# A change to a kernel

A Trainium2 kernel in raw Bass. Each change is traced through the code before it is run; then its result is given, and at the end why.

## The inputs

From the reference program:

~~~python
D_MODEL = 1024
BATCH = 1
SEQ = 2048
DEPTH = 1
CHUNK = 64
HEAD_DIM = 64
RMS_EPS = 1e-6
NEG_INF = -1e30
A_HEADS = 8
A_WIDTH = A_HEADS * HEAD_DIM
A_LEFT_CHUNKS = 8
A_BAND = (A_LEFT_CHUNKS + 1) * CHUNK
REL_CLIP = 256
REL_TABLE = 2 * REL_CLIP + 1
B_Q_HEADS = 8
B_KV_HEADS = 2
B_GROUP = B_Q_HEADS // B_KV_HEADS
B_WIDTH = B_Q_HEADS * HEAD_DIM
B_KV_WIDTH = B_KV_HEADS * HEAD_DIM
B_WINDOW = 128
B_WINDOW_CHUNKS = B_WINDOW // CHUNK
B_BAND = B_WINDOW_CHUNKS * CHUNK
N_BRANCHES = 2
IN_WIDTHS = (A_WIDTH, A_WIDTH, A_WIDTH, A_WIDTH,
             B_WIDTH, B_KV_WIDTH, B_KV_WIDTH, B_WIDTH,
             N_BRANCHES * D_MODEL)
IN_COLS = int(sum(IN_WIDTHS))
IN_SPLITS = [int(v) for v in np.cumsum(IN_WIDTHS)[:-1]]
ATTN_SCALE = HEAD_DIM ** -0.5
kernel_name = "hybrid_chunked_relbias_swa_sink_gated"
_drawn_inputs = setup_inputs
def setup_inputs(seed: int = 0) -> dict:
    key = jax.random.key(seed)
    ks = jax.random.split(key, 10)
    f32 = jnp.float32
    x = jax.random.normal(ks[0], (BATCH, SEQ, D_MODEL), f32)
    g_pre = 1.0 + 0.05 * jax.random.normal(ks[1], (DEPTH, D_MODEL), f32)
    w_in = jax.random.normal(ks[2], (DEPTH, D_MODEL, IN_COLS), f32) * D_MODEL ** -0.5
    rel_bias = 0.1 * jax.random.normal(ks[3], (DEPTH, A_HEADS, REL_TABLE), f32)
    sinks = 0.5 * jax.random.normal(ks[4], (DEPTH, B_Q_HEADS), f32)
    w_branch_a = jax.random.normal(ks[5], (DEPTH, A_WIDTH, D_MODEL), f32) * A_WIDTH ** -0.5
    w_branch_b = jax.random.normal(ks[6], (DEPTH, B_WIDTH, D_MODEL), f32) * B_WIDTH ** -0.5
    w_out = jax.random.normal(ks[7], (DEPTH, D_MODEL, D_MODEL), f32) * D_MODEL ** -0.5
    g_post = 1.0 + 0.05 * jax.random.normal(ks[8], (DEPTH, D_MODEL), f32)
    return {"x": x, "g_pre": g_pre, "w_in": w_in, "rel_bias": rel_bias, "sinks": sinks,
            "w_branch_a": w_branch_a, "w_branch_b": w_branch_b, "w_out": w_out,
            "g_post": g_post}
def setup_inputs(seed=0):
    import zlib
    import numpy as np
    out = dict(_drawn_inputs(seed))
    spreads = {}
    factors = {'rel_bias': 2.778, 'sinks': 4.803}
    for name, (base, spread) in spreads.items():
        noise = np.random.default_rng([zlib.crc32(name.encode()), seed]).standard_normal(out[name].shape)
        drawn = base * np.exp(spread * noise) if base else spread * noise
        out[name] = __import__('jax').numpy.asarray(drawn.astype(out[name].dtype))
    for name, factor in factors.items():
        out[name] = (out[name] * factor).astype(out[name].dtype)
    return out
~~~

## The kernel

This version passes the check below. Parts that the changes do not touch are left out, as marked.

~~~python
from contextlib import ExitStack
import concourse.bass as bass
from concourse import mybir
F32 = mybir.dt.float32
F32R = mybir.dt.float32r
ALU = mybir.AluOpType
ACT = mybir.ActivationFunctionType
AX = mybir.AxisListType
P = 128
D = 1024
KT = D // P
HD = 64
CHUNK = 64
NH = 8
HP = NH // 2
BLK = 512
TT = BLK // P
A_TILES = 5
A_KEYS = A_TILES * P
B_KEYS = 3 * CHUNK
REL = 513
REL_ROW = A_KEYS + P
REL_NEAR = REL_ROW - (A_KEYS - 1 - REL // 2)
EPS = 1e-6
# ... lines 25 to 31 stand in the diff
BANK_KB, BANK_VB = 4, 5
BANK_T = (7, 6)
BANK_H = (4, 5, 6, 7) * 2
# ... lines 35 to 43 stand in the diff
        count[slot] += n
        if first <= u < first + 2:
            return slot, count[slot]
    return count
FILLS = slot_fill(UNITS)
def build_block(nc, x, g_pre, w_in, rel_bias, sinks, w_branch_a, w_branch_b, w_out, g_post, out):
    S = x.shape[1]
    NB = S // BLK
    x_v = x.rearrange("a (b t p) d -> a b p t d", p=P, t=TT)[0]
# ... lines 53 to 59 stand in the diff
        def sb(name, shape, dt=F32):
            return ctx.enter_context(nc.sbuf_tensor(name, shape, dt))
        def sem(name):
            return ctx.enter_context(nc.semaphore(name))
        act_hi = sb("act_hi", [P, KT, BLK], F32R)
        act_lo = sb("act_lo", [P, KT, BLK], F32R)
        zx = sb("zx", [P, KT, BLK])
        x_rows = zx[:, :, :].rearrange("p k n -> p (k n)").rearrange("p (t d) -> p t d", t=TT)
# ... lines 68 to 91 stand in the diff
        sink = sb("sink", [P, 2, HP])
        nsink = sb("nsink", [P, 2, HP])
        rmax = sb("rmax", [P, 4])
        nmax = sb("nmax", [P, 4])
        rsum = sb("rsum", [P, 2, 4])
        rinv = sb("rinv", [P, 4])
        esink = sb("esink", [P, 2])
        ssx = sb("ssx", [P, TT])
# ... lines 100 to 105 left out
        ps = ctx.enter_context(nc.psum_tensor("ps", [P, 8, 512], F32))
        scores = [ps[:, 2 * j:2 * j + 2, :].rearrange("p b n -> p (b n)") for j in range(2)]
        hi_r, lo_r = m_parts[:, 0:KT, :], m_parts[:, KT:2 * KT, :]
        def cols(w, slot):
            return w[:, slot, :].rearrange("p (k c) -> p k c", k=KT)
        def rows(w, slot):
# ... lines 112 to 132 stand in the diff
        lo_ready = sem("lo_ready")
        unit_done = sem("unit_done")
        x_full = [sem(f"x_full{t}") for t in range(TT)]
# ... lines 136 to 140 left out
        turned = sem("turned")
        hT_hi = sem("hT_hi")
        hT_lo = sem("hT_lo")
        tanh_done = sem("tanh_done")
# ... lines 145 to 150 stand in the diff
        max_b = sem("max_b")
        nmax_b = sem("nmax_b")
        sink_arg = sem("sink_arg")
        exp_a = sem("exp_a")
        exp_b = sem("exp_b")
        exp_sink = sem("exp_sink")
        sum_b = sem("sum_b")
        inv_ready = sem("inv_ready")
        turn = [sem(f"turn{i}") for i in range(4)]
        pt_ready = [sem(f"pt_ready{i}") for i in range(4)]
        pv_done = sem("pv_done")
        y_ready = sem("y_ready")
        yt_done = sem("yt_done")
        yt_read = sem("yt_read")
        gate_read = sem("gate_read")
        yT_hi = sem("yT_hi")
        yT_lo = sem("yT_lo")
        merge_read = sem("merge_read")
        m_sum = sem("m_sum")
        m_hi = sem("m_hi")
        m_lo = sem("m_lo")
# ... lines 172 to 175 left out
        added = sem("added")
        res_full = sem("res_full")
        stored = sem("stored")
        ready = {n: sem(f"c_{n}") for n in ("dma", "ident0", "ident", "dist0", "dist1", "rel", "relrow", "relst",
# ... lines 180 to 182 left out
        def _(sp):
            def pair(slot, srcs, b, before):
                if before is not None:
                    sp.wait_ge(hi_ready, b * UNITS + before)
                    sp.wait_ge(lo_ready, b * UNITS + before)
                for dst, src in srcs(w_raw[:, slot, :]):
# ... lines 189 to 200 stand in the diff
                    sp.wait_ge(added, b * TT + t + 1)
                    sp.dma_start(out_v[b][:, t, :], out_rows[:, t, :]).then_inc(stored, 16)
            def body(b, first, last):
# ... lines 204 to 215 stand in the diff
                        sp.wait_ge(hi_ready, bb + (2 * slot - 2))
                        sp.wait_ge(lo_ready, bb + (2 * slot - 2))
                        sp.dma_start(w_raw[:, slot, :].rearrange("p (k c) -> p k c", k=KT),
                                     w_in_v[:, :, bass.ds(i * 512 + (C_G + 256 * slot), 256)]).then_inc(raw_full[slot], 16)
                for u0 in range(U_M, U_O, 4):
# ... lines 221 to 223 left out
                    if u0 == U_M and not last:
                        sp.wait_ge(yT_hi, b * KT + KT)
                        sp.wait_ge(yT_lo, b * KT + KT)
                        for t in range(TT):
                            sp.dma_start(x_rows[:, t, :], x_v[b + 1][:, t, :]).then_inc(x_full[t], 16)
# ... lines 229 to 238 stand in the diff
            sp.dma_start(pa[0:NH, 0, 0, 0:REL], rel_bias[0]).then_inc(ready["rel"], 16)
            with nc.allow_non_contiguous_dma(reason="1024 words, once"):
                sp.dma_start(gpre[:, :], g_pre[0].rearrange("(k p) -> p k", p=P)).then_inc(ready["dma"], 16)
            sp.dma_start(sink[:, :, :].rearrange("p j i -> p (j i)"), sinks[0:1, :].broadcast_to([P, NH])).then_inc(ready["dma"], 16)
            sp.dma_start(gpost[:, :], g_post[0:1, :].broadcast_to([P, D])).then_inc(ready["dma"], 16)
# ... lines 244 to 250 left out
        def _(pool):
# ... lines 252 to 258 left out
            pool.memset(mhalf[:, :], -0.5).then_inc(ready["mhalf"], 1)
            pool.memset(ident[:, :], 0.0).then_inc(ready["ident0"], 1)
            pool.wait_ge(ready["ident0"], 1)
            pool.affine_select(out=ident[:, :], in_=ident[:, :], compare_op=ALU.not_equal, fill=1.0, base=0,
                               pattern=[[-1, P]], channel_multiplier=1).then_inc(ready["ident"], 1)
# ... lines 264 to 276 stand in the diff
                                                (bias_a[HD:P, :, 0:CHUNK], MASKED),
                                                (dist_b[0:HD, 2 * CHUNK:B_KEYS], FAR),
                                                (dist_b[HD:P, 0:CHUNK], FAR)]):
                if n:
                    pool.wait_ge(ready["mask"], n)
# ... lines 282 to 288 left out
        def _(act):
            def split_hi(b, u, first, loop=0):
                slot, fill = slot_fill(u)
                act.wait_ge(raw_full[slot], b * (16 * FILLS[slot]) + loop * 16 + fill * 16)
                if not (first and u < 2):
                    act.wait_ge(unit_done, b * UNITS + loop * 4 + (u - 1))
                act.activation(part_unit(w_hi, u), raw_unit(u), ACT.Copy).then_inc(hi_ready, 1)
            def x_square(b, t, outs):
                act.wait_ge(x_full[t], b * 16 + 16)
                if outs is not None:
# ... lines 299 to 324 stand in the diff
                def step(i):
                    t, hp = divmod(i - 1, HP)
                    s = b * STEPS + i - 1
                    m = min(t + 1 if first else A_TILES, 4) * P
                    for j in range(2):
                        act.wait_ge(turn[j], s + 1)
# ... lines 331 to 336 stand in the diff
                            act.activation(y_a[:, k, :], zx[:, k, :], ACT.Copy).then_inc(yT_hi, 1)
                    act.wait_ge(unit_done, b * UNITS + (U_G + i))
                    if i == STEPS:
# ... lines 340 to 343 left out
                    act.activation(gates[:, i - 1, :], ps[:, BANK_G, :], ACT.Tanh, scale=0.5).then_inc(gate_read, 1)
                    if i < STEPS:
                        split_hi(b, U_G + i + 1, first)
                for u in range(U_G):
                    if U_ZA <= u < U_G:
# ... lines 349 to 357 stand in the diff
                    split_hi(b, U_M + c + 2, first)
                    act.wait_ge(m_sum, b * KT + c + 1)
                    act.activation(hi_r[:, c, :], pa[:, c % 2, 0, 0:BLK], ACT.Copy).then_inc(m_hi, 1)
                    if 2 <= c < 6 and not last:
                        x_square(b + 1, c - 2, None if first or c > 2 else b * (2 * TT))
                for u in range(U_O, UNITS):
# ... lines 364 to 372 left out
                    if u == U_O + 3:
                        for t in range(TT):
                            square(b, last, t, 0)
                    if u == U_O + 1 and not last:
# ... lines 377 to 384 stand in the diff
                n = half * TT + t
                act.wait_ge(unit_done, b * UNITS + (U_O + 4 + 4 * half))
                if n >= 2:
# ... lines 388 to 394 stand in the diff
            split_hi(0, 0, True)
            split_hi(0, 1, True)
            act.wait_ge(ready["dma"], 48)
# ... lines 398 to 404 left out
        def _(dve):
# ... lines 406 to 430 left out
                       .then_inc(hT_lo, 1)
            def add_rows(b, t):
                if t == 0:
# ... lines 434 to 440 stand in the diff
                    par = hp % 2
                    n = t + 1 if first else A_TILES
                    b0 = CHUNK if first and t == 0 else 0
# ... lines 444 to 460 stand in the diff
                    dve.wait_ge(nmax_b, s + 1)
                    dve.tensor_tensor(esink[:, :], sink[:, :, hp], nmax[:, 2:4], ALU.add).then_inc(sink_arg, 1)
                def values_of(t, hp):
                    s = b * STEPS + t * HP + hp
                    par = hp % 2
                    if not first:
                        dve.wait_ge(turn[2], s - STEPS + 1)
                        dve.tensor_copy(pa[:, par, :, 4 * P:5 * P],
# ... lines 469 to 486 stand in the diff
                    dve.wait_ge(exp_sink, s + 1)
                    dve.tensor_tensor(rsum[:, par, 2:4], rsum[:, par, 2:4], esink[:, :], ALU.add).then_inc(sum_b, 1)
                    dve.wait_ge(sum_b, s + 1)
                    dve.reciprocal(rinv[:, :], rsum[:, par, :]).then_inc(inv_ready, 1)
                def gate_y(t):
                    for br in range(2):
                        z_t = zx[:, br * HP:br * HP + HP, t * P:t * P + P]
                        dve.wait_ge(yt_done, b * (2 * TT) + (t * 2 + br + 1))
# ... lines 495 to 526 stand in the diff
                        dve.scalar_tensor_tensor(out=zx[:, n, :], in0=zx[:, n, :], scalar=1.0, in1=bank,
                                                 op0=ALU.add, op1=ALU.mult).then_inc(proj_read, 1)
                    split_lo(b, u + 2)
                    if u < TT and not first:
# ... lines 531 to 540 stand in the diff
                            dve.wait_ge(shifted, b * 4)
                        for t in range(TT):
                            dve.tensor_copy(v_a[:, TT + t, :], ps[:, BANK_VA[t], :]).then_inc(proj_read, 1)
# ... lines 544 to 553 left out
                for k in range(KT):
                    dve.wait_ge(yT_hi, b * KT + k + 1)
# ... lines 556 to 562 stand in the diff
                    dve.scalar_tensor_tensor(out=m, in0=gates[:, c, :], scalar=1.0, in1=ps[:, 2 * (c % 2), :],
                                             op0=ALU.add, op1=ALU.mult)
# ... lines 565 to 619 left out
            dve.tensor_copy(rel_row[:, 0:far], pa[0:NH, 0, 0, REL - 1:REL].broadcast_to([NH, far])).then_inc(ready["relrow"], 1)
            dve.tensor_copy(rel_row[:, far:REL_ROW], pa[0:NH, 0, 0, REL - REL_NEAR:REL][:, ::-1]).then_inc(ready["relrow"], 1)
# ... lines 622 to 629 left out
        def _(pe):
            def three(out_ap, lhs, rhs, start, stop):
                (lh, ll), (rh, rl) = lhs, rhs
                pe.matmul(out_ap, lh, rh, start=start, stop=False)
                pe.matmul(out_ap, lh, rl, start=False, stop=False)
                return pe.matmul(out_ap, ll, rh, start=False, stop=stop)
            def w_tile(slot, k):
                return cols(w_hi, slot)[:, k, :], cols(w_lo, slot)[:, k, :]
            def w_row(slot, k):
                return rows(w_hi, slot)[:, k, :], rows(w_lo, slot)[:, k, :]
            def a_cols(k):
                return act_hi[:, k, :], act_lo[:, k, :]
# ... lines 642 to 645 left out
            def a_tile(k, t):
                return act_hi[:, k, t * P:t * P + P], act_lo[:, k, t * P:t * P + P]
            def m_tile(k, t):
                return hi_r[:, k, t * P:t * P + P], lo_r[:, k, t * P:t * P + P]
            def turn_h(b, k):
# ... lines 651 to 653 left out
                for k in range(k, k + HP):
                    for t in range(TT):
                        m = pe.transpose(ps[:, BANK_H[k], t * P:t * P + P], x_rows[:, t, k * P:k * P + P], ident[:, :])
                    m.then_inc(turned, 1)
# ... lines 658 to 664 stand in the diff
                    for t in range(TT):
                        for i in range(2):
# ... lines 667 to 683 stand in the diff
                        m = three(ps[:, BANK_T[j], :], w_tile(j, k), a_cols(k), k == 0, k == KT - 1)
                    m.then_inc(unit_done, 1)
                with pe.Fori(0, (U_G - U_KA) // 2 - 1) as i:
                    for j in range(2):
                        pe.wait_ge(proj_read, b * 26 + i * 2 + (U_KA + j - 1))
# ... lines 689 to 693 left out
                def scores_of(t, hp):
                    s = b * STEPS + t * HP + hp
                    n = t + 1 if first else A_TILES
# ... lines 697 to 713 stand in the diff
                    s = b * STEPS + i - 1
                    par = hp % 2
                    n = t + 1 if first else A_TILES
                    whole = not (first and t == 0)
# ... lines 718 to 734 left out
                    pe.wait_ge(pt_ready[0], s + 1)
                    if n == A_TILES:
                        for j in range(2):
                            m = pe.transpose(ps[:, BANK_PT[0], j * P:j * P + P], pa[:, par, j, 4 * P:5 * P], ident[:, :])
# ... lines 739 to 750 stand in the diff
                        pe.wait_ge(y_ready, s)
                    v0 = TT + t - (n - 1)
                    if n == A_TILES:
                        pe.wait_ge(pt_ready[2], s - STEPS + 1)
                    for j in range(2):
                        for x in range(n):
                            pe.matmul(ps[:, BANK_Y, j * HD:j * HD + HD], pa[:, par, j, x * P:x * P + P],
# ... lines 758 to 769 stand in the diff
                    if i < STEPS:
                        m.then_inc(unit_done, 1)
                    if hp == HP - 1:
                        pe.wait_ge(y_ready, s + 1)
# ... lines 774 to 780 stand in the diff
                pe.wait_ge(proj_read, b * 26 + (U_G - 3))
                column_unit(b * UNITS + (U_G - 2), 0)
                scores_of(0, 0)
                pe.wait_ge(proj_read, b * 26 + (U_G - 2))
# ... lines 785 to 799 left out
                for u in range(U_O, UNITS):
                    half, i0 = (u - U_O) // 4, (u - U_O) % 4
# ... lines 802 to 826 left out
def kernel(**inputs):
    import numpy as _np
# ... lines 829 to 835 stand in the diff
        arrays[f"in_{name}"] = a
        args.append(nc.dram_tensor(f"in_{name}", a.shape, _mybir.dt.from_np(a.dtype), kind="ExternalInput").ap())
# ... lines 838 to 842 left out
~~~

## The check

Each version is built for the chip and then run in the instruction-level simulator with its race detector on. The run must end, and the outputs must be finite and agree with the reference within bounds. A version can fail by a data race, a semaphore race, a deadlock, NaN or inf, wrong values, a read of memory that it has not written, or a refusal by the build. The simulator fills memory that was never written with NaN and refuses most reads of bytes that still belong to an earlier tile. The race detector takes semaphore waits and drains, with what follows from them, as order. Queue order serves between TensorE's matmuls and transposes, except in the row-tile case below; on another engine it does not order a compute instruction's write after an earlier compute instruction's read, whatever the distance. It also counts as data races, when nothing orders them, two engines on one PSUM bank and 32-partition quadrant, reads included; two matmuls from different row tiles of one tiling mode into one bank and quadrant; and two Pool instructions in which different Q7 cores both read or both write the same 16 partitions, the cores being counted from each operand's start partition. A wait on an engine's compute instruction covers its earlier compute instructions. Most reads of SBUF or PSUM bytes last written under another tensor's name are refused, padding included.

## Change 1, to the kernel above

~~~diff
--- before.py
+++ after.py
@@ -25,7 +25,7 @@
 MASKED = -1e30
 FAR = 1e33
 C_QA, C_KA, C_VA, C_ZA, C_QB, C_KB, C_VB, C_ZB, C_G = 0, 512, 1024, 1536, 2048, 2560, 2688, 2816, 3328
-U_VA, U_KB, U_VB, U_KA, U_QA, U_QB, U_ZA, U_ZB, U_G, U_M, U_O, UNITS = 0, 4, 5, 6, 10, 14, 18, 22, 26, 42, 50, 58
+U_VA, U_VB, U_KB, U_KA, U_QA, U_QB, U_ZA, U_ZB, U_G, U_M, U_O, UNITS = 0, 4, 5, 6, 10, 14, 18, 22, 26, 42, 50, 58
 T_GROUPS = (C_KA, C_QA, C_QB, C_ZA, C_ZB)
 STEPS = TT * HP
 BANK_VA = (0, 1, 2, 3)
@@ -35,9 +35,9 @@
 BANK_PT = (4, 5)
 BANK_Y, BANK_G = 6, 7
 def slot_fill(u):
-    order = [(U_VA, 0, 1), (U_VA + 2, 1, 1), (U_KB, 0, 1)]
+    order = [(U_VA, 0, 1), (U_VA + 2, 1, 1), (U_VB, 0, 1)]
     for u0 in range(U_KA, UNITS, 4):
-        n = 2 if U_M <= u0 < U_O else 1
+        n = 3 if U_M <= u0 < U_O else 2 if U_QB <= u0 < U_ZA or U_ZB <= u0 < U_G else 1
         order += [(u0, 0, n), (u0 + 2, 1, n)]
     count = [0, 0]
     for first, slot, n in order:
@@ -53,7 +53,7 @@
     out_v = out.rearrange("a (b t p) d -> a b p t d", p=P, t=TT)[0]
     w_in_v = w_in[0].rearrange("(k p) c -> p k c", p=P)
     wa_v = w_branch_a[0].rearrange("(k p) c -> p k c", p=P)
-    wb_v = w_branch_b[0].rearrange("(k p) c -> p k c", p=P)
+    wb_v = w_branch_b[0].rearrange("(j k p) c -> j p k c", j=2, p=HD)
     w_out_v = w_out[0].rearrange("(k p) c -> p k c", p=P)
     rel_rows = nc.dram_tensor("rel_rows", (NH, P, REL_ROW), F32, kind="Internal").ap()
     with ExitStack() as ctx:
@@ -68,24 +68,25 @@
         gates_at = -(-nc.sbuf_base // 32) * 32
         gates = sb("gates", [P, 2 * KT, BLK])
         m_parts = nc.alloc_sbuf_tensor_at("m_parts", [P, 2 * KT, BLK], F32R, offset=gates_at)
+        q_parts = m_parts[:, 2 * KT - 2:2 * KT, :].rearrange("p a (x n) -> p (a x) n", n=P)\
+                                                  .rearrange("p (l j b) n -> p l j b n", l=2, j=2)
         q_at = -(-nc.sbuf_base // 32) * 32
         q = sb("q", [P, 2 * HP, BLK])
         y_a = nc.alloc_sbuf_tensor_at("y_a", [P, 2 * HP, BLK], F32R, offset=q_at)
         out_rows = q[:, :, :].rearrange("p k n -> p (k n)").rearrange("p (t d) -> p t d", t=TT)
-        k_a = sb("k_a", [P, HP, 2 * BLK])
+        k_a = sb("k_a", [P, NH, 2 * BLK], F32R)
         v_a = sb("v_a", [P, 2 * TT, NH * HD])
-        k_b = sb("k_b", [P, HD + BLK])
+        k_b = sb("k_b", [P, 2, HD + BLK], F32R)
         v_b = sb("v_b", [P, TT, 2 * HD])
-        v_bh = sb("v_bh", [P, TT + 1, 2 * HD])
+        v_bh = sb("v_bh", [P, TT + 1, HD])
         bias_a = sb("bias_a", [P, NH, A_KEYS])
         dist_b = sb("dist_b", [P, B_KEYS])
         w_raw = sb("w_raw", [P, 2, 2048])
         w_hi = sb("w_hi", [P, 2, 1024], F32R)
         w_lo = sb("w_lo", [P, 2, 1024], F32R)
         pa = sb("pa", [P, 2, 2, A_KEYS])
-        pb = sb("pb", [P, 2, 2, 2 * P])
-        y_rows = sb("y_rows", [P, 2 * NH * HD])
-        squares = sb("squares", [P, 1024])
+        pb = sb("pb", [P, 2, 2, B_KEYS])
+        squares = pa[:, :, 1, 0:BLK]
         gpost = sb("gpost", [P, D])
         gpre = sb("gpre", [P, KT])
         ident = sb("ident", [P, P])
@@ -112,21 +113,25 @@
             return w[:, slot, :].rearrange("p (k c) -> p k c", k=2)
         def as_f32(ap):
             return ap.bitcast(F32)
-        def res_rows(t):
-            return (pa[:, 0, :, :].rearrange("p j n -> p (j n)")[:, 0:D],
-                    pa[:, 1, :, :].rearrange("p j n -> p (j n)")[:, 0:D],
-                    pb[:, :, :, :].rearrange("p a j n -> p (a j n)"), y_rows[:, :])[t]
+        def b_thirds(par):
+            return pb[:, par, :, :].rearrange("p j n -> p (j n)").rearrange("p (a n) -> p a n", n=P)
         def raw_cols(slot, half):
             return w_raw[:, slot, :].rearrange("p (k c) -> p k c", k=KT)[:, :, half * P:half * P + P]
+        def of_heads(u):
+            return U_QB <= u < U_ZA or U_ZB <= u < U_G
         def raw_unit(u):
             slot, _ = slot_fill(u)
-            half = u % 2
-            if u < U_KB or u >= U_O:
+            half = 1 - u % 2 if u in (U_VB, U_KB) else u % 2
+            if u < U_VB or u >= U_O:
                 return w_raw[:, slot, half * 1024:half * 1024 + 1024]
+            if of_heads(u):
+                return w_raw[:, slot, :].rearrange("p (k j i d) -> p k j i d", j=2, i=2, d=HD)[:, :, :, half, :]
             return raw_cols(slot, half)
         def part_unit(w, u):
-            if u < U_KB or u >= U_O:
+            if u < U_VB or u >= U_O:
                 return w[:, u % 2, :]
+            if of_heads(u):
+                return w[:, u % 2, :].rearrange("p (k j d) -> p k j d", j=2, d=HD)
             return cols(w, u % 2)
         raw_full = [sem("raw_full0"), sem("raw_full1")]
         hi_ready = sem("hi_ready")
@@ -145,6 +150,11 @@
         proj_read = sem("proj_read")
         shifted = sem("shifted")
         qk_done = sem("qk_done")
+        v_staged = sem("v_staged")
+        v_turned = sem("v_turned")
+        k_hi = sem("k_hi")
+        q_hi = sem("q_hi")
+        q_lo = sem("q_lo")
         biased_b = sem("biased_b")
         nmax_a = sem("nmax_a")
         scores_read = sem("scores_read")
@@ -189,12 +199,19 @@
                     sp.dma_start(dst, src).then_inc(raw_full[slot], 16)
             def w_cols(c):
                 return lambda raw: [(raw.rearrange("p (k c) -> p k c", k=KT), w_in_v[:, :, c])]
+            def w_heads(c, h):
+                def srcs(raw):
+                    v = raw.rearrange("p (k j n) -> p k j n", k=KT, j=2)
+                    return [(v[:, :, j, :], w_in_v[:, :, c + (HP * j + h) * HD:c + (HP * j + h + 2) * HD])
+                            for j in range(2)]
+                return srcs
             def w_rows(src, k, c):
                 return lambda raw: [(raw.rearrange("p (k c) -> p k c", k=4), src[:, k:k + 4, c:c + 512])]
             def w_branches(c):
                 def srcs(raw):
                     v = raw.rearrange("p (k c) -> p k c", k=KT)
-                    return [(v[:, 0:4, :], wa_v[:, :, c]), (v[:, 4:8, :], wb_v[:, :, c])]
+                    return [(v[:, 0:4, :], wa_v[:, :, c])] + \
+                           [(v[HD * j:HD * j + HD, 4:8, :], wb_v[j][:, :, c]) for j in range(2)]
                 return srcs
             def store_rows(b):
                 for t in range(TT):
@@ -204,12 +221,23 @@
                 pair(0, w_rows(w_in_v, 0, C_VA), b, None if first else -2)
                 pair(1, w_rows(w_in_v, 4, C_VA), b, None if first else 0)
                 pair(0, w_cols(slice(C_KB, C_KB + 256)), b, U_VA + 2)
-                if not first:
+                if first:
+                    sp.wait_ge(ready["relrow"], 2)
+                    sp.dma_start(rel_rows, gates[0:NH, 0:2, :].rearrange("h a n -> h (a n)")[:, 0:REL_ROW]
+                                 .unsqueeze(1).broadcast_to([NH, P, REL_ROW])).then_inc(ready["relst"], 16)
+                else:
                     store_rows(b - 1)
                 for n, c in enumerate(T_GROUPS):
+                    if first and n == 1:
+                        sp.wait_ge(ready["relst"], 16)
+                        sp.dma_start(bias_a[:, :, :], bass.AP(
+                            tensor=rel_rows.tensor, offset=P - 1,
+                            ap=[[REL_ROW - 1, P], [P * REL_ROW, NH], [1, A_KEYS]])).then_inc(ready["bias"], 16)
                     u0 = U_KA + 4 * n
-                    pair(0, w_cols(slice(c, c + 256)), b, u0 - 2 if n else U_KA)
-                    pair(1, w_cols(slice(c + 256, c + 512)), b, u0 if n else U_KB)
+                    halves = [w_heads(c, 0), w_heads(c, 2)] if c in (C_QB, C_ZB) else \
+                             [w_cols(slice(c, c + 256)), w_cols(slice(c + 256, c + 512))]
+                    pair(0, halves[0], b, u0 - 2 if n else U_KA)
+                    pair(1, halves[1], b, u0 if n else U_VB)
                 with sp.Fori(0, 4) as i:
                     bb = b * UNITS + i * 4 + U_G
                     for slot in range(2):
@@ -229,10 +257,13 @@
                 for u0 in range(U_O, UNITS, 4):
                     for slot in range(2):
                         if u0 + 2 * slot == UNITS - 2:
-                            sp.wait_ge(m_lo, b * KT + KT)
-                            sp.wait_ge(m_hi, b * KT + KT)
+                            if last:
+                                sp.wait_ge(yT_hi, b * KT + KT)
+                                sp.wait_ge(yT_lo, b * KT + KT)
+                            else:
+                                sp.wait_ge(turned, b * KT + 2 * KT)
                             for t in range(TT):
-                                sp.dma_start(res_rows(t), x_v[b][:, t, :]).then_inc(res_full, 16)
+                                sp.dma_start(x_rows[:, t, :], x_v[b][:, t, :]).then_inc(res_full, 16)
                         pair(slot, w_rows(w_out_v, 4 * slot, 128 * (u0 - U_O)), b, u0 + 2 * slot - 2)
             for t in range(TT):
                 sp.dma_start(x_rows[:, t, :], x_v[0][:, t, :]).then_inc(x_full[t], 16)
@@ -264,13 +295,6 @@
             pool.iota(dist_b[:, :], pattern=[[-1, B_KEYS]], base=CHUNK, channel_multiplier=1,
                       allow_small_or_imprecise_dtypes=True).then_inc(ready["dist0"], 1)
             guess(var_x, 1)
-            pool.wait_ge(ready["relrow"], 2)
-            pool.dma_start(rel_rows, gates[0:NH, 0:2, :].rearrange("h a n -> h (a n)")[:, 0:REL_ROW]
-                           .unsqueeze(1).broadcast_to([NH, P, REL_ROW])).then_inc(ready["relst"], 16)
-            pool.wait_ge(ready["relst"], 16)
-            pool.dma_start(bias_a[:, :, :], bass.AP(
-                tensor=rel_rows.tensor, offset=P - 1,
-                ap=[[REL_ROW - 1, P], [P * REL_ROW, NH], [1, A_KEYS]])).then_inc(ready["bias"], 16)
             pool.wait_ge(ready["bias"], 16)
             pool.wait_ge(ready["dist1"], 1)
             for n, (place, value) in enumerate([(bias_a[0:HD, :, A_KEYS - CHUNK:A_KEYS], MASKED),
@@ -299,26 +323,39 @@
                     act.wait_ge(out_sq, outs)
                 if t:
                     act.wait_ge(sq_done, b * TT + t)
-                act.activation(squares[:, :], x_rows[:, t, :], ACT.Square, accum_out=ssx[:, t:t + 1])\
+                act.activation(squares, x_rows[:, t, :].rearrange("p (a n) -> p a n", a=2), ACT.Square,
+                               accum_out=ssx[:, t:t + 1])\
                    .then_inc(sq_done, 1)
             def h_high(b, k):
                 for k in range(k, k + HP):
                     act.wait_ge(turned, b * KT + k + 1)
                     act.activation(act_hi[:, k, :], ps[:, BANK_H[k], :], ACT.Copy, scale=gpre[:, k:k + 1])\
                        .then_inc(hT_hi, 1)
+            def k_high(dst, src):
+                for j in range(2):
+                    act.activation(dst(j)[0:HD], src[HD * j:HD * j + HD, :], ACT.Copy).then_inc(k_hi, 1)
             def body(b, first, last):
+                def q_high(t, hp):
+                    s = b * STEPS + t * HP + hp
+                    if (t, hp) != (0, 0):
+                        act.wait_ge(qk_done, s)
+                    for j in range(2):
+                        for half in range(2):
+                            act.activation(q_parts[HD * half:HD * half + HD, 0, j, :, :],
+                                           q[HD * j:HD * j + HD, hp::HP, t * P:t * P + P], ACT.Copy).then_inc(q_hi, 1)
                 def exps(t, hp):
                     s = b * STEPS + t * HP + hp
                     par = hp % 2
                     n = t + 1 if first else A_TILES
-                    nb = 2 * CHUNK if first and t == 0 else B_KEYS
+                    nb = P if first and t == 0 else B_KEYS
                     act.wait_ge(nmax_a, s + 1)
                     for j in range(2):
                         act.activation(pa[:, par, j, 0:n * P], pa[:, par, j, 0:n * P], ACT.Exp, bias=nmax[:, j:j + 1],
                                        accum_out=rsum[:, par, j:j + 1]).then_inc(exp_a, 1)
                     act.wait_ge(nmax_b, s + 1)
                     for j in range(2):
-                        act.activation(pb[:, par, j, B_KEYS - nb:B_KEYS], pb[:, par, j, B_KEYS - nb:B_KEYS], ACT.Exp,
+                        keys = slice(B_KEYS - nb, B_KEYS) if j else slice(0, nb)
+                        act.activation(pb[:, par, j, keys], pb[:, par, j, keys], ACT.Exp,
                                        bias=nmax[:, 2 + j:3 + j], accum_out=rsum[:, par, 2 + j:3 + j]).then_inc(exp_b, 1)
                     act.wait_ge(sink_arg, s + 1)
                     act.activation(esink[:, :], esink[:, :], ACT.Exp).then_inc(exp_sink, 1)
@@ -331,6 +368,8 @@
                         act.activation(pa[:, hp % 2, j, 0:m], ps[:, BANK_PT[j], 0:m], ACT.Copy).then_inc(pt_ready[j], 1)
                     if i < STEPS:
                         exps(*divmod(i, HP))
+                    if i + 1 < STEPS:
+                        q_high(*divmod(i + 1, HP))
                     if i == STEPS:
                         act.wait_ge(yt_read, b * (2 * TT) + 2 * TT - 1)
                         for k in range(HP):
@@ -349,9 +388,21 @@
                         act.wait_ge(unit_done, b * UNITS + u + 1)
                         act.activation(zx[:, u - U_ZA, :], ps[:, BANK_T[u % 2], :], ACT.Tanh, scale=0.5)\
                            .then_inc(tanh_done, 1)
+                    if u == U_KB:
+                        if not first:
+                            act.wait_ge(shifted, b * 4)
+                        act.wait_ge(unit_done, b * UNITS + u + 1)
+                        k_high(lambda j: k_b[:, j, HD:HD + BLK], ps[:, BANK_KB, :])
+                    if U_KA <= u < U_QA:
+                        act.wait_ge(unit_done, b * UNITS + u + 1)
+                        k_high(lambda j: k_a[:, 2 * (u - U_KA) + j, BLK:2 * BLK], ps[:, BANK_T[u % 2], :])
+                    if u == U_ZA + 2:
+                        act.wait_ge(proj_read, b * 26 + U_ZA)
+                        q_high(0, 0)
                     split_hi(b, u + 2, first)
                     if u == U_G - 2:
                         exps(0, 0)
+                        q_high(0, 1)
                 for i in range(1, STEPS + 1):
                     step(i)
                 for c in range(KT):
@@ -377,8 +428,8 @@
                         act.activation(k_a[:, :, 0:BLK], k_a[:, :, BLK:2 * BLK], ACT.Copy).then_inc(shifted, 1)
                     if u == U_O + 2 and not last:
                         act.activation(v_a[:, 0:TT, :], v_a[:, TT:2 * TT, :], ACT.Copy).then_inc(shifted, 1)
-                        act.activation(k_b[:, 0:HD], k_b[:, BLK:BLK + HD], ACT.Copy).then_inc(shifted, 1)
-                        act.activation(v_bh[0:HD, 0, :], v_bh[0:HD, TT, :], ACT.Copy).then_inc(shifted, 1)
+                        act.activation(k_b[:, :, 0:HD], k_b[:, :, BLK:BLK + HD], ACT.Copy).then_inc(shifted, 1)
+                        act.activation(v_bh[:, 0, :], v_bh[:, TT, :], ACT.Copy).then_inc(shifted, 1)
                 for t in range(TT):
                     square(b, last, t, 1)
             def square(b, last, t, half):
@@ -388,7 +439,7 @@
                     act.wait_ge(out_sq, b * (2 * TT) + (n - 1))
                 else:
                     act.wait_ge(sq_done, b * TT + (TT if last else 2 * TT))
-                act.activation(squares[:, 512 * (n % 2):512 * (n % 2) + 512], ps[:, half * TT + t, :], ACT.Square,
+                act.activation(squares[:, n % 2, :], ps[:, half * TT + t, :], ACT.Square,
                                accum_out=ssq[:, half, t:t + 1]).then_inc(out_sq, 1)
             for t in range(TT):
                 x_square(0, t, None)
@@ -434,7 +485,7 @@
                     dve.wait_ge(weighed, b * (2 * TT) + 2 * TT)
                     dve.wait_ge(res_full, b * (16 * TT) + 16 * TT)
                 dve.scalar_tensor_tensor(out=out_rows[:, t, :], in0=out_rows[:, t, :], scalar=rstd[:, t:t + 1],
-                                         in1=res_rows(t), op0=ALU.mult, op1=ALU.add).then_inc(added, 1)
+                                         in1=x_rows[:, t, :], op0=ALU.mult, op1=ALU.add).then_inc(added, 1)
             def body(b, first, last):
                 def scores_of(t, hp):
                     s = b * STEPS + t * HP + hp
@@ -444,17 +495,21 @@
                     dve.wait_ge(qk_done, s + 1)
                     for j in range(2):
                         slope = 2.0 ** (-8.0 / NH * (hp + HP * j + 1))
-                        dve.scalar_tensor_tensor(out=pb[:, par, j, b0:B_KEYS], in0=dist_b[:, b0:B_KEYS], scalar=-slope,
-                                                 in1=scores[j][:, A_KEYS + b0:A_KEYS + B_KEYS],
-                                                 op0=ALU.mult, op1=ALU.add).then_inc(biased_b, 1)
-                    for j in range(2):
-                        dve.tensor_tensor_reduce(pa[:, par, j, 0:n * P], scores[j][:, 0:n * P],
+                        pieces = [(b0, b0, B_KEYS)] if j else [(0, CHUNK, B_KEYS)] + ([] if b0 else [(P, 0, CHUNK)])
+                        for at, lo, hi in pieces:
+                            o = dve.scalar_tensor_tensor(
+                                out=pb[:, par, j, at:at + hi - lo], in0=dist_b[:, lo:hi], scalar=-slope,
+                                in1=scores[j][:, P + A_KEYS + lo:P + A_KEYS + hi], op0=ALU.mult, op1=ALU.add)
+                        o.then_inc(biased_b, 1)
+                    for j in range(2):
+                        dve.tensor_tensor_reduce(pa[:, par, j, 0:n * P], scores[j][:, P:P + n * P],
                                                  bias_a[:, 2 * hp + j, A_KEYS - n * P:A_KEYS], 1.0, -3e38,
                                                  ALU.add, ALU.max, rmax[:, j:j + 1]).then_inc(scores_read, 1)
                     dve.wait_ge(scores_read, s * 2 + 2)
                     dve.tensor_scalar(nmax[:, 0:2], rmax[:, 0:2], -1.0, None, ALU.mult).then_inc(nmax_a, 1)
                     dve.wait_ge(biased_b, s * 2 + 2)
-                    dve.tensor_reduce(rmax[:, 2:4], pb[:, par, :, b0:B_KEYS], AX.X, ALU.max).then_inc(max_b, 1)
+                    dve.tensor_reduce(rmax[:, 2:4], b_thirds(par)[:, 0:3:2, :] if b0 else pb[:, par, :, :],
+                                      AX.X, ALU.max).then_inc(max_b, 1)
                     dve.wait_ge(max_b, s + 1)
                     dve.scalar_tensor_tensor(out=nmax[:, 2:4], in0=rmax[:, 2:4], scalar=-1.0, in1=nsink[:, :, hp],
                                              op0=ALU.mult, op1=ALU.min).then_inc(nmax_b, 1)
@@ -469,18 +524,33 @@
                                         ps[:, BANK_PT[0], 0:2 * P].rearrange("p (j n) -> p j n", j=2))\
                            .then_inc(pt_ready[2], 1)
                     dve.wait_ge(turn[3], s + 1)
-                    turned_b = ps[:, BANK_PT[1], :].rearrange("p (j n) -> p j n", j=2)
-                    if not (first and t == 0):
-                        dve.tensor_copy(pb[0:HD, par, :, 0:P], turned_b[0:HD, :, 0:P])
-                    dve.tensor_copy(pb[:, par, :, P:2 * P], turned_b[:, :, P:2 * P]).then_inc(pt_ready[3], 1)
+                    step3 = slice(0, 3, 2) if first and t == 0 else slice(0, 3)
+                    dve.tensor_copy(b_thirds(par)[:, step3, :],
+                                    ps[:, BANK_PT[1], 0:3 * P].rearrange("p (a n) -> p a n", n=P)[:, step3, :])\
+                       .then_inc(pt_ready[3], 1)
+                    if t * HP + hp + 2 < STEPS:
+                        q_low(*divmod(t * HP + hp + 2, HP))
                     dve.wait_ge(inv_ready, s + 1)
                     dve.wait_ge(pv_done, s + 1)
-                    y_h = y_rows[:, :].rearrange("p (h d) -> p h d", d=HD)
                     acc = ps[:, BANK_Y, 0:4 * HD].rearrange("p (h d) -> p h d", d=HD)
-                    dve.tensor_tensor(y_h[:, 2 * hp:2 * hp + 2, :], acc[:, 0:2, :],
-                                      rinv[:, 0:2].unsqueeze(2).broadcast_to([P, 2, HD]), ALU.mult)
-                    dve.tensor_tensor(y_h[:, NH + hp:NH + hp + HP + 1:HP, :], acc[:, 2:4, :],
-                                      rinv[:, 2:4].unsqueeze(2).broadcast_to([P, 2, HD]), ALU.mult).then_inc(y_ready, 1)
+                    for br in range(2):
+                        y = dve.tensor_tensor(q[:, br * HP + hp, t * P:t * P + P].rearrange("p (j d) -> p j d", j=2),
+                                              acc[:, 2 * br:2 * br + 2, :],
+                                              rinv[:, 2 * br:2 * br + 2].unsqueeze(2).broadcast_to([P, 2, HD]), ALU.mult)
+                    y.then_inc(y_ready, 1)
+                def q_low(t, hp):
+                    s = b * STEPS + t * HP + hp
+                    dve.wait_ge(q_hi, s * 4 + 4)
+                    for j in range(2):
+                        rows_j = slice(HD * j, HD * j + HD)
+                        dve.tensor_tensor(q_parts[0:HD, 1, j, :, :], q[rows_j, hp::HP, t * P:t * P + P],
+                                          as_f32(q_parts[rows_j, 0, j, :, :]), ALU.subtract).then_inc(q_lo, 1)
+                def k_low(n, dst, src):
+                    dve.wait_ge(k_hi, b * (2 * TT + 2) + 2 * n + 2)
+                    for j in range(2):
+                        o = dve.tensor_tensor(dst(j)[HD:P], src[HD * j:HD * j + HD, :], as_f32(dst(j)[0:HD]),
+                                              ALU.subtract)
+                    return o
                 def inverse_of(t, hp):
                     s = b * STEPS + t * HP + hp
                     par = hp % 2
@@ -495,32 +565,19 @@
                         dve.tensor_tensor(z_t, ps[:, BANK_PT[br], :].rearrange("p (k n) -> p k n", k=HP), z_t, ALU.mult)\
                            .then_inc(yt_read, 1)
                 for u in range(U_G):
-                    if u >= U_KB:
+                    if u >= U_VB:
                         dve.wait_ge(unit_done, b * UNITS + u + 1)
                     bank = ps[:, BANK_T[u % 2], :]
-                    if u == U_KB:
-                        if not first:
-                            dve.wait_ge(shifted, b * 4)
-                        dve.tensor_copy(k_b[:, HD:HD + BLK], ps[:, BANK_KB, :]).then_inc(proj_read, 1)
-                    elif u == U_VB:
-                        if not first:
-                            dve.wait_ge(shifted, b * 4)
-                        dve.tensor_copy(v_bh[0:HD, 1:TT + 1, :].rearrange("p t c -> p (t c)"), ps[HD:P, BANK_VB, :])
-                        dve.tensor_copy(v_b[:, :, :].rearrange("p t c -> p (t c)"), ps[:, BANK_VB, :])\
-                           .then_inc(proj_read, 1)
+                    if u == U_VB:
+                        dve.tensor_copy(pa[:, 0, 0, 0:BLK], ps[:, BANK_VB, :]).then_inc(v_staged, 1)
+                    elif u == U_KB:
+                        k_low(0, lambda j: k_b[:, j, HD:HD + BLK], ps[:, BANK_KB, :]).then_inc(proj_read, 1)
                     elif U_KA <= u < U_QA:
-                        dve.tensor_copy(k_a[:, u - U_KA, BLK:2 * BLK], bank).then_inc(proj_read, 1)
-                    elif U_QA <= u < U_QB:
+                        k_low(1 + u - U_KA, lambda j: k_a[:, 2 * (u - U_KA) + j, BLK:2 * BLK], bank).then_inc(proj_read, 1)
+                    elif U_QA <= u < U_ZA:
                         if not first and u == U_QA:
                             dve.wait_ge(stored, b * (16 * TT))
                         dve.tensor_scalar(q[:, u - U_QA, :], bank, HD ** -0.5, None, ALU.mult).then_inc(proj_read, 1)
-                    elif U_QB <= u < U_ZA:
-                        n = u - U_QB
-                        half = n // 2
-                        for i in range(2):
-                            o = dve.tensor_scalar(q[HD * half:HD * half + HD, HP + (2 * n + i) % HP, :],
-                                                  ps[HD * i:HD * i + HD, BANK_T[u % 2], :], HD ** -0.5, None, ALU.mult)
-                        o.then_inc(proj_read, 1)
                     elif u >= U_ZA:
                         n = u - U_ZA
                         dve.wait_ge(tanh_done, b * KT + n + 1)
@@ -531,10 +588,22 @@
                         if u == 0:
                             refine(2 * b)
                         add_rows(b - 1, u)
+                    if u == U_ZA + 2:
+                        q_low(0, 0)
+                    if u == U_KB:
+                        dve.wait_ge(v_turned, b + 1)
+                        if not first:
+                            dve.wait_ge(shifted, b * 4)
+                        v_rows = ps[:, BANK_VB, :].rearrange("p (t c) -> p t c", t=TT)
+                        for j in range(2):
+                            dve.tensor_copy(v_bh[HD * j:HD * j + HD, 1:TT + 1, :],
+                                            v_rows[HD:P, :, HD * j:HD * j + HD])
+                        dve.tensor_copy(v_b[:, :, :], v_rows).then_inc(proj_read, 1)
                     if u == U_G - 2:
                         if first:
                             dve.wait_ge(ready["mask"], 4)
                         scores_of(0, 0)
+                        q_low(0, 1)
                     if u == U_VA + 3:
                         dve.wait_ge(unit_done, b * UNITS + u + 1)
                         if not first:
@@ -556,7 +625,7 @@
                     hi, lo = (y_a[:, k, :], y_a[:, HP + k, :]) if k < HP else (act_hi[:, k, :], act_lo[:, k, :])
                     dve.tensor_tensor(lo, zx[:, k, :], as_f32(hi), ALU.subtract).then_inc(yT_lo, 1)
                 split_lo(b, U_M + 1)
-                b_side = pb[:, 0, :, :].rearrange("p j n -> p (j n)")
+                b_side = pb[:, :, :, :].rearrange("p a j n -> p (a j n)")[:, 0:BLK]
                 for c in range(KT):
                     m = pa[:, c % 2, 0, 0:BLK]
                     dve.wait_ge(unit_done, b * UNITS + U_M + c + 1)
@@ -658,7 +727,7 @@
             def body(b, first, last):
                 if not first:
                     pe.wait_ge(weighed, b * (2 * TT) - TT)
-                for u in range(U_VA, U_KB):
+                for u in range(U_VA, U_VB):
                     pe.wait_ge(lo_ready, b * UNITS + u + 1)
                     if first:
                         pe.wait_ge(hT_lo, 2 * u + 2)
@@ -667,17 +736,17 @@
                             k = 2 * u + i
                             m = three(ps[:, BANK_VA[t], :], a_tile(k, t), w_row(u % 2, i), k == 0, k == KT - 1)
                     m.then_inc(unit_done, 1)
-                pe.wait_ge(lo_ready, b * UNITS + U_KB + 1)
                 if not first:
                     pe.wait_ge(weighed, b * (2 * TT))
-                for k in range(KT):
-                    m = three(ps[:, BANK_KB, :], w_tile(U_KB % 2, k), a_cols(k), k == 0, k == KT - 1)
-                m.then_inc(unit_done, 1)
-                pe.wait_ge(lo_ready, b * UNITS + U_VB + 1)
+                for u, bank in (U_VB, BANK_VB), (U_KB, BANK_KB):
+                    pe.wait_ge(lo_ready, b * UNITS + u + 1)
+                    for k in range(KT):
+                        m = three(ps[:, bank, :], w_tile(u % 2, k), a_cols(k), k == 0, k == KT - 1)
+                    m.then_inc(unit_done, 1)
+                pe.wait_ge(v_staged, b + 1)
                 for t in range(TT):
-                    for k in range(KT):
-                        m = three(ps[:, BANK_VB, t * P:t * P + P], a_tile(k, t), w_tile(U_VB % 2, k), k == 0, k == KT - 1)
-                m.then_inc(unit_done, 1)
+                    m = pe.transpose(ps[:, BANK_VB, t * P:t * P + P], pa[:, 0, 0, t * P:t * P + P], ident[:, :])
+                m.then_inc(v_turned, 1)
                 def column_unit(u, j):
                     pe.wait_ge(lo_ready, u + 1)
                     for k in range(KT):
@@ -697,17 +766,18 @@
                     k0 = (TT + t - (n - 1)) * P
                     if (t, hp) != (0, 0):
                         pe.wait_ge(scores_read, s * 2)
-                    for j in range(2):
-                        rows_j = slice(HD * j, HD * j + HD)
-                        q_a, q_b = q[rows_j, hp, t * P:t * P + P], q[rows_j, HP + hp, t * P:t * P + P]
-                        m1 = min(n, 4) * P
-                        pe.matmul(scores[j][:, 0:m1], q_a, k_a[rows_j, hp, k0:k0 + m1], start=True, stop=True)
-                        if n == A_TILES:
-                            pe.matmul(scores[j][:, 4 * P:5 * P], q_a, k_a[rows_j, hp, k0 + 4 * P:k0 + 5 * P],
-                                      start=True, stop=True)
+                    pe.wait_ge(q_lo, s * 2 + 2)
+                    for j in range(2):
                         b0 = CHUNK if first and t == 0 else 0
-                        m = pe.matmul(scores[j][:, A_KEYS + b0:A_KEYS + B_KEYS], q_b,
-                                      k_b[rows_j, t * P + b0:t * P + B_KEYS], start=True, stop=True)
+                        for br, head, c0, m0, m1 in ((0, k_a[:, 2 * hp + j, :], k0, P, min(n, 3) * P),
+                                                     (0, k_a[:, 2 * hp + j, :], k0 + 3 * P, 4 * P, (n - 3) * P),
+                                                     (1, k_b[:, j, :], t * P + b0, P + A_KEYS + b0, B_KEYS - b0)):
+                            if m1 <= 0:
+                                continue
+                            pe.matmul(scores[j][:, m0:m0 + m1], q_parts[:, 0, j, br, :], head[:, c0:c0 + m1],
+                                      start=True, stop=False)
+                            m = pe.matmul(scores[j][:, m0:m0 + m1], q_parts[0:HD, 1, j, br, :], head[0:HD, c0:c0 + m1],
+                                          start=False, stop=True)
                     m.then_inc(qk_done, 1)
                 def step(i):
                     t, hp = divmod(i - 1, HP)
@@ -739,12 +809,8 @@
                         m.then_inc(turn[2], 1)
                     pe.wait_ge(pt_ready[1], s + 1)
                     pe.wait_ge(exp_b, s * 2 + 2)
-                    for j in range(2):
-                        m = pe.transpose(ps[:, BANK_PT[1], (2 * j + 1) * P:(2 * j + 2) * P], pb[:, par, j, CHUNK:B_KEYS],
-                                         ident[:, :])
-                        if whole:
-                            m = pe.transpose(ps[0:CHUNK, BANK_PT[1], 2 * j * P:2 * j * P + P], pb[:, par, j, 0:CHUNK],
-                                             ident[:, :])
+                    for x in range(3) if whole else (0, 2):
+                        m = pe.transpose(ps[:, BANK_PT[1], x * P:x * P + P], b_thirds(par)[:, x, :], ident[:, :])
                     m.then_inc(turn[3], 1)
                     gate_part(hp, range(ks[1], ks[2]))
                     if i > 1:
@@ -758,12 +824,13 @@
                                       v_a[:, v0 + x, (2 * hp + j) * HD:(2 * hp + j + 1) * HD],
                                       start=(x == 0), stop=(x == n - 1))
                     pe.wait_ge(pt_ready[3], s + 1)
+                    pt = b_thirds(par)
                     for j in range(2):
                         acc = ps[:, BANK_Y, (2 + j) * HD:(3 + j) * HD]
                         if whole:
-                            pe.matmul(acc, pb[0:CHUNK, par, j, 0:P], v_bh[0:CHUNK, t, j * HD:j * HD + HD],
+                            pe.matmul(acc, pt[HD * j:HD * j + HD, 1, :], v_bh[HD * j:HD * j + HD, t, :],
                                       start=True, stop=False)
-                        m = pe.matmul(acc, pb[:, par, j, P:2 * P], v_b[:, t, j * HD:j * HD + HD],
+                        m = pe.matmul(acc, pt[:, 2 * j, :], v_b[:, t, j * HD:j * HD + HD],
                                       start=not whole, stop=True)
                     m.then_inc(pv_done, 1)
                     m = gate_part(hp, range(ks[2], ks[3]))
@@ -774,7 +841,7 @@
                         for br in range(2):
                             for x in range(HP):
                                 m = pe.transpose(ps[:, BANK_PT[br], x * P:x * P + P],
-                                                 y_rows[:, (br * HP + x) * P:(br * HP + x + 1) * P], ident[:, :])
+                                                 q[:, br * HP + x, t * P:t * P + P], ident[:, :])
                             m.then_inc(yt_done, 1)
                     if i == STEPS:
                         gate_part(hp, range(ks[3], ks[4])).then_inc(unit_done, 1)
@@ -829,7 +896,7 @@
     import concourse.bacc as _bacc
     from concourse import mybir as _mybir
     from concourse.bass_utils import run_bass_kernel_spmd as _run
-    nc = _bacc.Bacc("TRN2", target_bir_lowering=False, num_devices=1, dynamic_dma_scratch_size=4096)
+    nc = _bacc.Bacc("TRN2", target_bir_lowering=False, num_devices=1, dynamic_dma_scratch_size=1024)
     arrays, args = {}, []
     for name in _INS:
         a = _np.ascontiguousarray(inputs[name])
~~~

### Trace

1. Hunks in order.
- U_VB/U_KB swapped (4, 5); `slot_fill` counts become 2 for QB/ZB and 3 for M.
- `wb_v` split by j. `q_parts` lies on m_parts slots 14-15. k_a, k_b become F32R with per-head hi/lo; v_bh 64 wide; pb 192 wide; y_rows removed; squares lie in pa.
- `b_thirds`, `of_heads`, raw/part views; five semaphores.
- SP: `w_heads`, three-part w_branches, rel/bias DMAs moved from Pool, residual rows loaded into x_rows.
- ACT: k_high, q_high, new exp slices, shifts.
- DVE: score offsets, pieces, thirds, y into q, q_low, k_low, V staging, b_side.
- PE: V transposed back in bank 5, split score matmuls, thirds, PV operands, y from q.
- Scratch 4096 to 1024.

2. Space. Bytes: act 32768, zx 16384, gates 32768, q 16384, k_a 32768, v_a 16384, k_b 4608, v_b 2048, v_bh 1280, bias_a 20480, dist_b 768, w_raw 16384, w_hi/w_lo 16384, pa 10240, pb 3072, gpost 4096, gpre 32, ident 512, printed small ones 168. The sum is 227528. The Trainium skill's SBUF page gives 224 KiB = 229376 per partition; less 1024 scratch and what Bass keeps for itself leaves about 228,200, so about 660 bytes remain for lines 100-105. Those lines are left out; the visible names there (ssq, rstd, mhalf) are small. No Pool DMA is printed any more, so the smaller scratch serves nothing visible.

3. Raw fills. VB: `half = 1 - u % 2` gives u=4 half 1 (V columns) and u=5 half 0 (K columns), as loaded from C_KB. w_heads issues 2 DMAs, w_branches 3, matching n=2 and n=3. Gate groups stay at 1, which the `loop*16` form needs. `before` values: KA waits for 6, slot 1 waits for 4, so units 2 and 3 are split. Counts agree.

4. Head order. w_heads(c, h) loads heads 4j+h and 4j+h+1; the view k,j,i,d at `half` gives head 4j+h+half, 8*2*64 = 1024 words. Unit 14+n writes q slot 4+n, rows 64j for head n+4j. ZB gives the same order in zx, and `wb_v` row (j k p) is head 4j+k. Consistent end to end.

5. Is the V round trip ordered? Unit 4 writes V^T in bank 5; DVE waits unit_done 5, copies to pa, raises v_staged. PE runs unit 5 into bank 4, waits v_staged, transposes into bank 5, raises v_turned; DVE waits it before reading. The earlier rel read of pa by DVE precedes lo_ready, which PE waits for before unit_done, so the write is ordered. At u=5 k_low raises proj_read 5, the v_b copy raises 6. PE unit 6 waits 5, unit 7 waits 6. Total stays 26. No cycle: split_lo(7) comes before the v_turned wait and needs only unit_done 6.

6. k parts. k_hi rises 2 per call, 5 calls, 10 = `2*TT+2`. k_low waits 2n+2, so ACT and DVE never read the bank together. Its inputs are one PSUM and one SBUF operand. In later blocks ACT waits `shifted, b*4`: k_a, v_a, k_b, v_bh make 4. The left columns are unread in the first block since n = t+1 and b0 = 64.

7. q parts. q_high raises 4 per step, q_low waits s*4+4 and raises 2, PE waits s*2+2. ACT's (0,0) waits proj_read 18, units 0..17. For every other step it waits qk_done s, so PE has finished the last use. q_low's two SBUF inputs both start at 64j, the same quadrant. Do gates slots 14 and 15 clash? They are written at steps 15 and 16, after exps(15) has waited for scores of step 15, the last use of q_parts. Closed.

8. q_low(s+2) stands inside values_of. Its q_high follows exps(s+1), which needs DVE scores_of(s+1). The DVE step order is in left-out lines; only (0,0) then q_low(0,1) is printed, and that order works. No printed line makes a cycle.

9. Score columns. A: 128..512 in the first bank and 512..768 in the second; B: 768..960. n=3 skips the middle piece, n=5 gives widths 384 and 256. Each pair is start then accumulate, done back to back, so the next start clears only finished groups. hi·[hi;lo] plus lo·hi gives the three products.

10. pb thirds. j=0 stores keys 64..191 at 0..127 and 0..63 at 128..191; j=1 is natural. Third 1 thus holds old keys of j=0 in rows 0-63 and j=1 in rows 64-127 after transpose, matching `v_bh[HD*j...]`. First t=0 uses thirds 0 and 2 only, in max, exp, transpose, copy and PV. Nothing unwritten is read.

11. Row tiles in BANK_Y. With `whole`, j=0 uses rows 0-63 and j=1 rows 64-127, both into bank 6 on all quadrants. The Trainium skill's PSUM page says that different row tiles of one tiling mode into one bank × quadrant collide. Does anything separate them? The order is 64@0, full K=128, 64@64, full K=128. The full matmul is in another mode and occupies the rows of both neighbours, so each neighbour is ordered with it, and the two half tiles are ordered through it. This closes if order is transitive, as the detector's "what follows from them" suggests.

12. y in q. Slot (t,hp) is written after pv_done s+1, which follows PE's wait on q_lo and hence q_hi. y_a hi slots 0-3 wait yt_read 2*TT-1; lo slots follow DVE's last yt_done wait. QA's overwrite waits `stored`.

13. Residual in x_rows. Non-last waits turned b*8+16, all of the next block's transposes. Banks 4-7 are also output banks of units 54-57, so those transposes must come before them and cannot depend on the last weight pair. ACT's x squares precede its h_high, which must empty those banks before k=4..7 are transposed; the wait itself is in left-out lines. Last waits yT_hi and yT_lo. add_rows reads precede tanh's zx writes through lo_ready and unit_done.

14. squares in pa[:, :, 1] are disjoint from the rel load, the merge buffer and the V stage. The moved DMAs keep the relrow and relst waits on SP; Pool still waits bias 16. b_side takes 512 of 768 words.

15. Weighing. No fault follows from a printed line. The riskiest access is the pair of row tiles into BANK_Y, closed by the full-height matmul between them; next come the tight space and the unseen DVE step order. The forecast is a pass.

Verdict before the run: it passes the check (chance of passing: 74 in 100).

### Result

The version failed with a data race.

~~~text
PsumBankConflict: PSUM bank conflict (core 0): PE WRITE(ps) and the earlier PE WRITE(ps) both use PSUM bank 6, partitions 0-31, and nothing orders them: the earlier instruction is PE instruction #874 and engine PE is only synchronized with PE instructions through #863. PSUM collision: two Tensor Engine matmuls from different row tiles (stationary operands at SBUF partitions 0 and 64, tiling mode 64x128) write the same PSUM bank quadrant (partitions 0-127 and 0-127) without ordering. The PE array runs different row tiles of one tiling mode concurrently; on trn2 this is NRT error 1004 (PSUM_COLLISION) at 4 or more fp32 columns per matmul and silently wrong sums at 1-2 columns.
Prior Instruction I-6037 :  PE Matmult wait:S[pt_ready3]>=5 out=[dt.float32@ps_set+3200:[[4096, 128], [1, 64]]] in=[dt.float32@v_bh_set+64:[[320, 64], [1, 64]], dt.float32@pb_set+128:[[768, 64], [1, 128]]] start_tensor_calc=True stop_tensor_calc=False tile_size=(64, 128) tile_position=(0, 0) 
Current Instruction I-6039 :  PE Matmult out=[dt.float32@ps_set+3264:[[4096, 128], [1, 64]]] in=[dt.float32@v_bh_set+20544:[[320, 64], [1, 64]], dt.float32@pb_set+49280:[[768, 64], [1, 128]]] start_tensor_calc=True stop_tensor_calc=False tile_size=(64, 128) tile_position=(64, 0) 
~~~

## Trying a fix

Step 11 names this pair: I-6037 (tile_position (0, 0), `v_bh_set+64`) and I-6039 ((64, 0)) in bank 6. `pt_ready3>=5` means s = 4, the first `whole` step. For the checker the full-height matmul between them orders nothing; PE needs a completion wait or an explicit drain before the second half tile.

~~~diff
--- before.py
+++ after.py
@@ -156,4 +156,5 @@
         q_hi = sem("q_hi")
         q_lo = sem("q_lo")
+        tile_done = sem("tile_done")
         biased_b = sem("biased_b")
         nmax_a = sem("nmax_a")
@@ -829,8 +830,12 @@
                         acc = ps[:, BANK_Y, (2 + j) * HD:(3 + j) * HD]
                         if whole:
+                            if j:
+                                pe.wait_ge(tile_done, s + 1)
                             pe.matmul(acc, pt[HD * j:HD * j + HD, 1, :], v_bh[HD * j:HD * j + HD, t, :],
                                       start=True, stop=False)
                         m = pe.matmul(acc, pt[:, 2 * j, :], v_b[:, t, j * HD:j * HD + HD],
                                       start=not whole, stop=True)
+                        if j == 0:
+                            m.then_inc(tile_done, 1)
                     m.then_inc(pv_done, 1)
                     m = gate_part(hp, range(ks[2], ks[3]))
~~~

Head 0's full matmul raises `tile_done` once in every step, also where `whole` is false, so s + 1 is its exact count. The wait covers the earlier half tile. The next step's tile at row 0 follows `y_ready`, hence `pv_done`. Score matmuls of 64 rows all start at partition 0. The wait needs only earlier PE work, so no cycle arises, and no SBUF is added. Later blocks, not reached by the failed run, may still hide a fault. Chance of passing: 83 in 100.

The patched version passed the check.

The run confirms that a PE completion wait between the two half tiles ends the conflict, and that the later blocks hid no second fault that the check reports; the patched version was not run on a chip. The patch cures the fault and keeps the whole change. It makes head 1's half tile wait for head 0's full matmul too, which the conflict does not ask for. Raising `tile_done` at head 0's half tile would wait for less, but that increment would come only in `whole` steps, so the awaited count would have to change.

## Why change 1 failed

The check text decides: queue order serves between TensorE's matmuls and transposes, "except in the row-tile case below"; the Trainium skill's PSUM page also leaves that order to software. Before the change both heads used `pb[0:CHUNK, par, j, 0:P]`, one row tile, where queue order serves. Whether a full-height matmul between them already separates the tiles on a chip is not settled here.

The trace in hindsight. Step 11 went wrong. It found the right pair and bank, then closed with "each neighbour is ordered with it, and the two half tiles are ordered through it", "if order is transitive". That put a condition in place of a check. The phrase "what follows from them", which it leaned on, belongs in the check text to semaphore waits and drains, so queue order offers no chain through a third matmul. The printed loop holds no wait or increment between the j=0 half tile and the j=1 half tile, and `m.then_inc(pv_done, 1)` comes only after both. That was enough to forecast the data race.

Step 11 also did not record that the pair is safe from one step to the next, through `pe.wait_ge(y_ready, s)`. Step 15 repeated the false closure by naming the full-height matmul as the closing line. The byte total of step 2, the `k_hi` count of step 6 and the q counts of step 7 hold on recount.

To carry over. When two matmuls of one tiling mode write the same PSUM bank and quadrant from different row tiles, look for a semaphore wait or a drain, or a chain that follows from them, that orders the second after the first. A full-height matmul issued between them does not count as order for this checker.
